# A change to a kernel

A Trainium2 kernel in raw Bass. Each change is traced through the code before it is run; then its result is given, and at the end why.

## The inputs

From the reference program:

~~~python
D_MODEL = 1024
BATCH = 1
SEQ = 512
DEPTH = 2
N_META = 16
HG_HEADS = 8
HG_KDIM = 128
HG_VDIM = 128
HG_WIDTH = HG_HEADS * HG_VDIM
HG_QK_WIDTH = HG_HEADS * HG_KDIM
CHUNK = 16
AT_HEADS = 8
AT_HEAD_DIM = 64
AT_WIDTH = AT_HEADS * 2 * AT_HEAD_DIM
MIX_WIDTH = HG_WIDTH + AT_WIDTH
Q_BLOCK = 128
ROPE_THETA = 10000.0
NORM_EPS = 1e-6
F_FLOOR = 1e-30
IN_COLS = (HG_QK_WIDTH, HG_QK_WIDTH, HG_QK_WIDTH, HG_WIDTH, HG_WIDTH,
           AT_WIDTH, AT_WIDTH, AT_WIDTH, AT_WIDTH)
IN_WIDTH = 9216
kernel_name = "hymba_hgrn2_diffattn_encoder"
_drawn_inputs = setup_inputs
def setup_inputs(seed: int = 0) -> dict:
    key = jax.random.key(seed)
    ks = jax.random.split(key, 10)
    f32 = jnp.float32
    return {
        "x": jax.random.normal(ks[0], (BATCH, SEQ, D_MODEL), f32),
        "meta_tokens": jax.random.normal(ks[1], (N_META, D_MODEL), f32),
        "norm_g": 1.0 + 0.02 * jax.random.normal(ks[2], (DEPTH, D_MODEL), f32),
        "w_in": jax.random.normal(ks[3], (DEPTH, D_MODEL, IN_WIDTH), f32) * D_MODEL ** -0.5,
        "hg_lb_logits": jax.random.normal(ks[4], (DEPTH, 2, HG_QK_WIDTH), f32),
        "hg_norm_g": 1.0 + 0.02 * jax.random.normal(ks[5], (DEPTH, HG_VDIM), f32),
        "diff_lambda": 0.1 * jax.random.normal(ks[6], (DEPTH, 4, AT_HEAD_DIM), f32),
        "diff_subln_g": 1.0 + 0.02 * jax.random.normal(ks[7], (DEPTH, 2 * AT_HEAD_DIM), f32),
        "w_out": jax.random.normal(ks[8], (DEPTH, MIX_WIDTH, D_MODEL), f32) * MIX_WIDTH ** -0.5,
        "final_norm_g": 1.0 + 0.02 * jax.random.normal(ks[9], (D_MODEL,), f32),
    }
def setup_inputs(seed=0):
    import zlib
    import numpy as np
    out = dict(_drawn_inputs(seed))
    spreads = {}
    factors = {'hg_norm_g': 4.737, 'diff_subln_g': 6.23, 'final_norm_g': 2.855}
    for name, (base, spread) in spreads.items():
        noise = np.random.default_rng([zlib.crc32(name.encode()), seed]).standard_normal(out[name].shape)
        drawn = base * np.exp(spread * noise) if base else spread * noise
        out[name] = jnp.asarray(drawn.astype(out[name].dtype))
    for name, factor in factors.items():
        out[name] = (out[name] * factor).astype(out[name].dtype)
    return out
~~~

## The kernel

This version passes the check below. Parts that the changes do not touch are left out, as marked.

~~~python
import math
from contextlib import ExitStack
import concourse.bass as bass
import numpy as np
from concourse import mybir
P = 128
DEPTH = 2
D_MODEL = 1024
N_META = 16
SEQ = 512
T = N_META + SEQ
HALF = T // 2
HG_HEADS = 8
AT_HEADS = 8
AT_HEAD_DIM = 64
HEADS = HG_HEADS + AT_HEADS
KT = D_MODEL // P
IN_TILES = 9216 // P
OUT_TILES = D_MODEL // P
NORM_EPS = 1e-6
F_FLOOR = 1e-30
ROPE_THETA = 10000.0
N_CHUNKS = SEQ // P
LEVELS = 8
META_LEVELS = 5
HG_TILES = ("zf", "zb", "q", "v", "g")
AT_TILES = ("aq", "ak", "av", "ag")
STAGE_USE = {"zf": 0, "zb": 1, "g": 2, "aq": 0, "ak": 1, "ag": 2}
TOTALS_AT = {}
_at = 0
for _m in (2, 4, 8, 16, 32, 64, 128):
    TOTALS_AT[_m] = _at
    _at += T // _m
TOTALS = _at
def layer_units():
    units = []
    for c in range(HEADS):
        units += [(what, c, i, c - 1) for i, what in enumerate(HG_TILES if c < HG_HEADS else AT_TILES)]
        if c == HG_HEADS + 1:
            units += [("outA", c, j, c - 1) for j in range(OUT_TILES)]
    return units + [("outB", HEADS, j, HEADS - 1) for j in range(OUT_TILES)]
UNITS = layer_units()
LAYER_UNITS = len(UNITS)
FIRST_UNIT = {c: next(i for i, u in enumerate(UNITS) if u[1] == c and u[0] != "outA") for c in range(HEADS)}
OUT_A_END = max(i for i, u in enumerate(UNITS) if u[0] == "outA") + 1
OUT_B = LAYER_UNITS - OUT_TILES
TURN_KEYS = LEVELS + 1
HG_STEPS = LEVELS + 5
AT_STEPS = 2 * 6 + 1
DECAY_STEP = TURN_KEYS + 1
STACK_STEP = 2 * 5 - 1
HG_FEED = (2, 3, 3, 3, 3, 3, 4, 4, 3, 3, 3, 4, 2)
AT_FEED = (3, 3, 3, 2, 2, 3, 2, 3, 2, 3, 2, 2, 2)
EARLY_K = KT - 1
EARLY_FED = EARLY_K + 4
STACK_AFTER = {FIRST_UNIT[c] + (12 if c == HG_HEADS + 1 else 6): c - HG_HEADS for c in range(HG_HEADS, HEADS)}
def steps_of(c):
    return HG_STEPS if c < HG_HEADS else AT_STEPS
def mix_step(c):
    return HG_STEPS - 2 if c < HG_HEADS else 3
def share_fed(c, s):
    shares = HG_FEED if c < HG_HEADS else AT_FEED
    return sum(shares[:s + 1]) / sum(shares)
def fed_units(c):
    fed = [i for i, u in enumerate(UNITS) if u[3] == c]
    return fed[0], fed[-1] + 1
def pieces_by(c, s):
    if s < 0:
        return 0
    first, last = fed_units(c)
    pieces = EARLY_FED if c == HEADS - 1 else (last - first) * KT
    return round(share_fed(c, s) * pieces)
def units_after(c, s):
    first, _ = fed_units(c)
    if c == HEADS - 1:
        return range(0)
    return range(first + pieces_by(c, s - 2) // KT, first + pieces_by(c, s - 1) // KT)
def units_left(c):
    return units_after(c, steps_of(c)) if c >= 0 else ()
def units_followed(c, s):
    def spread_out(c):
        return c > HG_HEADS
    last = steps_of(c) - 1
    if not spread_out(c):
        units = [*units_after(c, s)]
    elif s % 2 == 1:
        units = [*units_after(c, s - 2), *units_after(c, s - 1)]
    else:
        units = []
    if s == 1 and c > 0:
        end = steps_of(c - 1)
        late = [i for t in (end - 2, end - 1) for i in units_after(c - 1, t)] if spread_out(c - 1) else []
        units = [*late, *units_left(c - 1), *units]
    return units
def encoder_trunk(nc, x_t, w_units, norm_g, lb_logits, hg_gain, lambdas, at_gain, final_g,
                  level_masks, identity, rope, out_t):
    f32 = mybir.dt.float32
    f32r = mybir.dt.float32r
    i32 = mybir.dt.int32
    ALU = mybir.AluOpType
    ACT = mybir.ActivationFunctionType
    X = mybir.AxisListType.X
    N_RAW = 2
    N_CUT = 3
    ctx = ExitStack()
    with ctx:
        def sb(name, shape, dt=f32):
            return ctx.enter_context(nc.sbuf_tensor(name, shape, dt))
        def sem(name):
            return ctx.enter_context(nc.semaphore(name))
# ... lines 111 to 134 left out
        decay = sb("decay", [P, 4, T])
# ... lines 136 to 162 left out
        proj = [ctx.enter_context(nc.psum_tensor(f"proj{i}", [P, 2, 512], f32)) for i in range(2)]
        pair = ctx.enter_context(nc.psum_tensor("pair", [P, 2, 512], f32))
        main = ctx.enter_context(nc.psum_tensor("main", [P, 512], f32))
        meta = ctx.enter_context(nc.psum_tensor("meta", [P, 512], f32))
# ... lines 167 to 177 left out
        decay_set = sem("decay_set")
        qk_ready = sem("qk_ready")
# ... lines 180 to 208 left out
        h_sq = sem("h_sq")
        h_sq_added = sem("h_sq_added")
        h_sq_summed = sem("h_sq_summed")
        u_ready = sem("u_ready")
# ... lines 213 to 227 left out
        def chunk(c):
            return slice(N_META + c * P, N_META + (c + 1) * P)
        def evac_count(t):
            return t // 2 + 1
        def squares(j):
            return slice((j % N_CHUNKS) * P, (j % N_CHUNKS + 1) * P)
        def two(ap):
            return ap.rearrange("p (h n) -> p h n", h=2)
        def block_half(x, m, half):
            first = 0 if m < N_META else N_META
            return x[:, :, first:T].rearrange("p a (b h m) -> p a b h m", h=2, m=m)[:, :, :, half, :]
        def block_totals(a, m, half):
            n = (T if m <= N_META else SEQ) // m
            skip = 1 if m == N_META else 0
            src = gate_f[:, a, 0:T] if m == 1 else \
                totals[:, a, TOTALS_AT[m] + skip:TOTALS_AT[m] + n]
            return src.rearrange("p a (b h) -> p a b h", h=2)[:, :, :, half]
        def u_out(k):
            if k < 4:
                return decay[:, k, N_META:T]
            return qkk[:, (k - 4) // 2, (k - 4) % 2, N_META:T]
        block = ctx.enter_context(nc.Block())
        @block.sync
        def _(sp):
            def stack_other(a):
                sp.wait_ge(stack_hi, 4 * (a + 1))
                for comp, rows in enumerate(comps):
                    sp.dma_start(k_stack[comps[1 - comp], comp, :].bitcast(f32),
                                 k_stack[rows, comp, :].bitcast(f32)).then_inc(stacked, 16)
                sp.wait_ge(stack_lo, 4 * a + 2)
                for comp, rows in enumerate(comps):
                    sp.dma_start(q_stack[comps[1 - comp], comp, :].bitcast(f32), gate_f[rows, 2, :])\
                        .then_inc(stacked, 16)
# ... lines 261 to 268 left out
                                     (lam_in[:, :, :, :], lambdas)):
                        sp.dma_start(dst, src).then_inc(consts_in, 16)
                if u >= N_RAW:
                    sp.wait_ge(lo_cut, u - N_RAW + 1)
                sp.dma_start(w_raw[:, u % N_RAW, :, :], w_units[u]).then_inc(raw_in[u % N_RAW], 16)
                if u % LAYER_UNITS in STACK_AFTER:
                    stack_other(u // LAYER_UNITS * AT_HEADS + STACK_AFTER[u % LAYER_UNITS])
            for k in range(KT):
                sp.wait_ge(out_ready, k + 1)
                sp.dma_start(out_t[k], u_out(k)).then_inc(out_stored, 16)
            sp.wait_ge(out_stored, 16 * KT)
        @block.gpsimd
        def _(pool):
            pool.memset(ones[:, :], 1.0).then_inc(ones_set, 1)
            pool.memset(eps_count[:, :], D_MODEL * NORM_EPS).then_inc(ones_set, 1)
            pool.memset(o_sums[:, :], 0.0).then_inc(ones_set, 1)
            pool.memset(minus_half[:, :], -0.5).then_inc(ones_set, 1)
            def cut_low(u):
                pool.wait_ge(hi_cut, u + 1)
                pool.tensor_tensor(w_lo[:, u % N_CUT, :, :], w_raw[:, u % N_RAW, :, :],
                                   w_hi[:, u % N_CUT, :, :].bitcast(f32), ALU.subtract)\
                    .then_inc(lo_cut, 1)
            def set_decay(l, c):
                g = l * HG_HEADS + c
                if g > 0:
                    pool.wait_ge(qk_ready, 10 * g)
                pool.memset(decay[:, 1, :], 1.0).then_inc(decay_set, 1)
                pool.memset(decay[:, 3, :], 1.0).then_inc(decay_set, 1)
            def invert_rms(n):
                pool.wait_ge(sq_ready, n + 1)
                if n > 0:
                    pool.wait_ge(o_scaled, n)
                pool.tensor_scalar(o_inv[:, :], o_sums[:, :], P * NORM_EPS, None, ALU.add)\
                    .then_inc(pool_step, 1)
                pool.wait_ge(pool_step, n + 1)
                pool.tensor_tensor(o_inv[:, :], o_inv[:, :], minus_half[:, :], ALU.pow)\
                    .then_inc(o_inv_ready, 1)
            def cut_mixed(n):
                pool.wait_ge(mix_hi_ready, n + 1)
                pool.tensor_tensor(mix_lo[:, n % 8, :], mixed_t[:, :],
                                   mix_hi[:, n % 8, :].bitcast(f32), ALU.subtract)\
                    .then_inc(mix_lo_ready, 1)
            for u in range(N_CUT):
                cut_low(u)
            for l in range(DEPTH):
                base = l * LAYER_UNITS
                def follow(units):
                    for i in units:
                        if base + i + N_CUT < DEPTH * LAYER_UNITS:
                            cut_low(base + i + N_CUT)
                follow(range(len(HG_TILES)))
                set_decay(l, 0)
                for c in range(HEADS):
                    n = l * HEADS + c
                    for s in range(steps_of(c)):
                        if s == mix_step(c) and c > 0:
                            cut_mixed(n - 1)
                        if s == DECAY_STEP and c + 1 < HG_HEADS:
                            set_decay(l, c + 1)
                        follow(units_after(c, s))
                    invert_rms(n)
                    follow(units_left(c))
                cut_mixed(l * HEADS + HEADS - 1)
                follow(range(OUT_B, LAYER_UNITS))
        @block.scalar
        def _(act):
            own = [0]
            first_squares = [0]
            def step(ins):
                own[0] += 1
                ins.then_inc(act_step, 1)
                return own[0]
            def cut_high(u):
                act.wait_ge(raw_in[u % N_RAW], 16 * (u // N_RAW + 1))
                if u >= N_CUT:
                    act.wait_ge(unit_done, u - N_CUT + 1)
                act.activation(w_hi[:, u % N_CUT, :, :], w_raw[:, u % N_RAW, :, :], ACT.Copy)\
                    .then_inc(hi_cut, 1)
            def square_h(n, k):
                if n == 0:
                    act.wait_ge(x_in[k], 16)
                else:
                    t = (n - 1) * LAYER_UNITS + OUT_B + k
                    act.wait_ge(evacuated[t % 2], evac_count(t))
                if k >= 4:
                    act.wait_ge(h_sq_added, n * (KT - 1) + max(k - 4, 1))
                act.activation(decay[:, k % 4, :], h[:, k, :], ACT.Square).then_inc(h_sq, 1)
            def root(n):
                act.wait_ge(h_sq_summed, n + 1)
                act.activation(two(sq[:, :]), pair[:, :, both], ACT.Sqrt, bias=eps_count[:, :])\
                    .then_inc(root_ready, 1)
            def load_root_table():
                step(act.activation(warm[:, :], eps_count[:, :], ACT.Sqrt))
            def set_decay(l, c):
                g = l * HG_HEADS + c
                act.wait_ge(stage_read, 3 * (l * HEADS + c) + 2)
                if g > 0:
                    act.wait_ge(qk_ready, 10 * g)
                act.activation(decay[:, 0:4:2, :], gate_f[:, 0:2, :], ACT.Copy).then_inc(decay_set, 1)
                act.activation(gate_f[:, 2, :], gate_f[:, 0, :], ACT.Copy).then_inc(decay_set, 1)
            def cut_u(l):
                for k in range(KT):
                    act.wait_ge(u_ready, l * KT + k + 1)
                    act.activation(u_hi[:, k, :], qk_dec[:, (k % 4) // 2, k % 2, :], ACT.Copy)\
                        .then_inc(u_hi_ready, 1)
            def evacuate(l, i):
                what, c, j, _ = UNITS[i]
                t = l * LAYER_UNITS + i
                src = proj[t % 2][:, :, both]
                if what in ("outA", "outB"):
                    act.wait_ge(unit_done, t + 1)
                else:
                    act.wait_ge(unit_done, t + 1)
                    use = (l * HEADS + c) * 3 + STAGE_USE.get(what, 0)
                    if what in HG_TILES and l * HG_HEADS + c > 0:
                        act.wait_ge(k_scaled, 2 * (l * HG_HEADS + c))
                    if what not in ("q", "v", "av") and use >= 2:
                        act.wait_ge(stage_read, use - 1)
                    a, b = two(stage[:, use % 2, 0, :]), two(stage[:, use % 2, 1, :])
                    done = evacuated[t % 2]
                    if what in ("zf", "zb"):
                        d = 0 if what == "zf" else 1
                        row = d * HG_HEADS + c
                        if t == 0:
                            act.wait_ge(bounds_ready, 1)
                        step(act.activation(a, src, ACT.Sigmoid))
                        act.activation(b, src, ACT.Sigmoid, scale=-1.0).then_inc(done, 1)
                        act.wait_ge(done, evac_count(t))
                        act.activation(qkk[:, c % 2, 1 + d, :], stage[:, use % 2, 1, :], ACT.Copy,
                                       scale=one_minus_lb[:, l, row:row + 1]).then_inc(k_scaled, 1)
                    elif what == "q":
                        act.activation(two(qkk[:, c % 2, 0, :]), src, ACT.Copy).then_inc(done, 1)
                    elif what in ("v", "av"):
                        act.activation(two(v_t[:, :]), src, ACT.Copy).then_inc(done, 1)
                    elif what in ("g", "ag"):
                        if what == "g":
                            step(act.activation(a, src, ACT.Sigmoid))
                        else:
                            step(act.activation(a, src, ACT.Tanh, scale=0.5))
                        act.activation(b, src, ACT.Copy).then_inc(done, 1)
                    else:
                        act.activation(a, src, ACT.Copy,
                                       scale=AT_HEAD_DIM ** -0.5 if what == "aq" else 1.0)\
                            .then_inc(done, 1)
                if t + N_CUT < DEPTH * LAYER_UNITS:
                    cut_high(t + N_CUT)
            def copy_v(n):
                act.wait_ge(v_turned, n + 1)
                step(act.activation(v_main[:, :, :], main[:, :].rearrange("p (c n) -> p c n", c=4), ACT.Copy))
                act.activation(v_meta[:, :], meta[0:N_META, 0:P], ACT.Copy).then_inc(v_ready, 1)
            def scale_output(n):
                act.wait_ge(o_inv_ready, n + 1)
                for j in range(N_CHUNKS + 1):
                    rows = P if j < N_CHUNKS else N_META
                    ins = act.activation(o_rows[0:rows, j, :], o_rows[0:rows, j, :], ACT.Copy,
                                         scale=o_inv[0:rows, j:j + 1])
                    if j < N_CHUNKS:
                        step(ins)
                    else:
                        ins.then_inc(o_scaled, 1)
            def copy_diagonal(g):
                act.wait_ge(level_done, g * LEVELS + 1)
                act.activation(score[:, :, :], pair[:, 0, :].rearrange("p (c n) -> p c n", c=N_CHUNKS),
                               ACT.Copy).then_inc(level_read, 1)
            def hgrn(l, c, s):
                n, g = l * HEADS + c, l * HG_HEADS + c
                if s == 1:
                    copy_diagonal(g)
                if s == 2 and c > 0:
                    scale_output(n - 1)
                if s == TURN_KEYS:
                    copy_v(n)
                    act.wait_ge(k_turned, 2 * g + 1)
                    act.activation(cols[:, 0:4, :], pair[:, 0, :].rearrange("p (c n) -> p c n", c=4),
                                   ACT.Copy).then_inc(k_ready, 1)
                if s == TURN_KEYS + 1:
                    act.wait_ge(k_turned, 2 * g + 2)
                    step(act.activation(cols[:, 4:7, :],
                                        pair[:, 1, 0:3 * P].rearrange("p (c n) -> p c n", c=3), ACT.Copy))
                    act.activation(cols[0:N_META, 7, :], meta[0:N_META, 0:P], ACT.Copy)\
                        .then_inc(k_ready, 1)
                if s == HG_STEPS - 1:
                    if n > 0:
                        act.wait_ge(o_turned, 2 * n)
# ... lines 453 to 466 left out
            def attend(l, c, s):
                n, a = l * HEADS + c, l * AT_HEADS + c - HG_HEADS
                i, comp = s // 2, s % 2
                if i < 5:
                    rows = P if i < 4 else N_META
                    if comp == 0 and i >= 2:
                        act.wait_ge(p_ready, a * 5 + i - 1)
                    act.wait_ge(max_ready, a * 10 + 2 * i + comp + 1)
# ... lines 475 to 477 left out
                if s == 1:
                    copy_v(n)
                if comp == 0 and 2 <= i < 7:
                    j = i - 2
                    rows = P if j < 4 else N_META
# ... lines 483 to 498 left out
                    if j == 0:
                        first_squares[0] = own[0]
                if comp == 1 and 1 <= i < 6:
                    j = i - 1
                    rows = P if j < 4 else N_META
# ... lines 504 to 509 left out
            def stack_high(l, c):
                a = l * AT_HEADS + c - HG_HEADS
                act.wait_ge(stage_read, 3 * (l * HEADS + c) + 2)
                for i, stack in enumerate((q_stack, k_stack)):
                    for comp, rows in enumerate(comps):
                        act.activation(stack[rows, comp, :], gate_f[rows, i, :], ACT.Copy)\
                            .then_inc(stack_hi, 1)
            def round_mixed(l, c):
                n = l * HEADS + c
                if c >= HG_HEADS:
                    act.wait_ge(unit_done, l * LAYER_UNITS + OUT_A_END)
                act.wait_ge(mixed, n + 1)
                act.activation(mix_hi[:, c % 8, :], mixed_t[:, :], ACT.Copy).then_inc(mix_hi_ready, 1)
            act.wait_ge(ones_set, 4)
            load_root_table()
            for k in range(KT):
                square_h(0, k)
            cut_high(0)
            root(0)
            for u in range(1, N_CUT):
                cut_high(u)
            for l in range(DEPTH):
                cut_u(l)
                if l == 0:
                    act.wait_ge(lb_max, 1)
                    act.activation(lb_work[:, 0:2, :], lb_work[:, 0:2, :], ACT.Exp).then_inc(lb_exp, 1)
                    act.wait_ge(lb_max, 2)
                    act.activation(lam_sum[:, :, :], lam_sum[:, :, :], ACT.Exp).then_inc(lb_exp, 1)
                for i in range(len(HG_TILES)):
                    evacuate(l, i)
                set_decay(l, 0)
                for c in range(HEADS):
                    for s in range(steps_of(c)):
                        (hgrn if c < HG_HEADS else attend)(l, c, s)
                        if s == STACK_STEP and HG_HEADS <= c + 1 < HEADS:
                            stack_high(l, c + 1)
                        if s == mix_step(c) and c > 0:
                            round_mixed(l, c - 1)
                        if s == DECAY_STEP and c + 1 < HG_HEADS:
                            set_decay(l, c + 1)
                        for i in [*(units_left(c - 1) if s == 0 else ()), *units_after(c, s)]:
                            evacuate(l, i)
                round_mixed(l, HEADS - 1)
                act.wait_ge(act_step, own[0])
                load_root_table()
                for i in range(OUT_B, LAYER_UNITS):
                    evacuate(l, i)
                    square_h(l + 1, i - OUT_B)
                root(l + 1)
        @block.vector
        def _(dve):
            own = [0]
            def step(ins):
                own[0] += 1
                ins.then_inc(dve_step, 1)
                return own[0]
            def after(w):
                dve.wait_ge(dve_step, w)
            def prepare_lower_bounds():
                dve.wait_ge(consts_in, 16 * 8)
                w = step(dve.tensor_tensor(lb_work[:, 2, :], lb[:, 0, :], lb[:, 1, :], ALU.max))
                after(w)
                step(dve.tensor_tensor(lb_work[:, 0, :], lb[:, 0, :], lb_work[:, 2, :], ALU.subtract))
                dve.tensor_tensor(lb_work[:, 1, :], lb[:, 1, :], lb_work[:, 2, :], ALU.subtract)\
                    .then_inc(lb_max, 1)
                w = step(dve.tensor_tensor(lam_prod[:, :, :], lam_in[:, :, 0, :], lam_in[:, :, 1, :],
                                           ALU.mult))
                after(w)
                dve.tensor_reduce(lam_sum[:, :, :].rearrange("p a b -> p (a b)"), lam_prod[:, :, :],
                                  axis=X, op=ALU.add).then_inc(lb_max, 1)
                dve.wait_ge(lb_exp, 1)
                w = step(dve.tensor_tensor(lb_work[:, 2, :], lb_work[:, 0, :], lb_work[:, 1, :], ALU.add))
                after(w)
                w = step(dve.reciprocal(lb_work[:, 3, :], lb_work[:, 2, :]))
                after(w)
                step(dve.tensor_tensor(lb_work[:, 0, :], lb_work[:, 0, :], lb_work[:, 3, :], ALU.mult))
                w = step(dve.tensor_tensor(lb_work[:, 1, :], lb_work[:, 1, :], lb_work[:, 3, :], ALU.mult))
                after(w)
                w = step(dve.tensor_tensor(lb_work[:, 2, :], lb_work[:, 0, :], lb_work[:, 1, :], ALU.add))
                after(w)
                step(dve.tensor_tensor(lb[:, 0, :], lb_work[:, 0, :], lb_work[:, 0, :], ALU.subtract))
                w = step(dve.tensor_tensor(lb[:, 1, :], lb_work[:, 2, :], lb_work[:, 0, :], ALU.subtract))
                after(w)
                dve.tensor_scalar(one_minus_lb[:, :, :], lb[:, :, :], -1.0, 1.0, ALU.mult, ALU.add)\
                    .then_inc(bounds_ready, 1)
                dve.wait_ge(bounds_ready, 1)
                dve.wait_ge(lb_exp, 2)
                for l in range(DEPTH):
                    init = 0.8 - 0.6 * math.exp(-0.3 * l)
                    w = step(dve.tensor_tensor(lam[:, l:l + 1], lam_sum[:, l, 0:1], lam_sum[:, l, 1:2],
                                               ALU.subtract))
                    after(w)
                    step(dve.tensor_scalar(lam[:, l:l + 1], lam[:, l:l + 1], -1.0, -init, ALU.mult, ALU.add))
                    step(dve.tensor_scalar(g_at[:, l:l + 1], g_at[:, l:l + 1],
                                           math.sqrt(P) * (1.0 - init) * 0.5, None, ALU.mult))
                step(dve.tensor_scalar(g_hg[:, :], g_hg[:, :], math.sqrt(P), None, ALU.mult))
                w = step(dve.tensor_scalar(g_final[:, :], g_final[:, :], math.sqrt(D_MODEL), None, ALU.mult))
                after(w)
            def add_squares(n, k):
                dve.wait_ge(h_sq, n * KT + k + 1)
                if k > 1:
                    dve.wait_ge(h_sq_added, n * (KT - 1) + k - 1)
                dve.tensor_tensor(sq[:, :], decay[:, 0, :] if k == 1 else sq[:, :], decay[:, k % 4, :],
                                  ALU.add).then_inc(h_sq_added, 1)
            def invert_roots(n):
                dve.wait_ge(root_ready, n + 1)
                after(step(dve.reciprocal(sq[:, :], sq[:, :])))
            def norm_u(l):
                invert_roots(l)
                for k in range(KT + 1):
                    if k < KT:
                        if k >= 4:
                            dve.wait_ge(u_lo_ready, l * KT + k - 4 + 1)
                        dve.scalar_tensor_tensor(qk_dec[:, (k % 4) // 2, k % 2, :], h[:, k, :],
                                                 g_in[:, l, k:k + 1], sq[:, :], ALU.mult, ALU.mult)\
                            .then_inc(u_ready, 1)
                    if k > 0:
                        j = k - 1
                        dve.wait_ge(u_hi_ready, l * KT + j + 1)
                        dve.tensor_tensor(u_lo[:, j, :], qk_dec[:, (j % 4) // 2, j % 2, :],
                                          u_hi[:, j, :].bitcast(f32), ALU.subtract)\
                            .then_inc(u_lo_ready, 1)
            def norm_out():
                invert_roots(DEPTH)
                for k in range(KT):
                    dve.scalar_tensor_tensor(u_out(k), h[:, k, N_META:T], g_final[:, k:k + 1],
                                             sq[:, N_META:T], ALU.mult, ALU.mult).then_inc(out_ready, 1)
            def follow(l, i):
                what, c, j, _ = UNITS[i]
                t = l * LAYER_UNITS + i
                n = l * HEADS + c
                if what in ("outA", "outB"):
                    dve.wait_ge(unit_done, t + 1)
                    dve.tensor_tensor(two(h[:, j, :]), two(h[:, j, :]), proj[t % 2][:, :, both], ALU.add)\
                        .then_inc(evacuated[t % 2], 1)
                    return
                if what in ("q", "v", "av"):
                    return
                use = n * 3 + STAGE_USE[what]
                dve.wait_ge(evacuated[t % 2], evac_count(t))
                if use:
                    dve.wait_ge(stage_read, use)
                a, b = stage[:, use % 2, 0, :], stage[:, use % 2, 1, :]
                if what in ("zf", "zb"):
                    d = 0 if what == "zf" else 1
                    row = d * HG_HEADS + c
                    oml = one_minus_lb[:, l, row:row + 1]
                    w = step(dve.tensor_scalar(a, a, oml, lb[:, l, row:row + 1], ALU.mult, ALU.add))
                    after(w)
                    dve.tensor_scalar(gate_f[:, d, :], a, F_FLOOR, None, ALU.max)\
                        .then_inc(stage_read, 1)
                elif what == "g":
                    dve.tensor_tensor(gates[:, c % 2, :], a, b, ALU.mult).then_inc(stage_read, 1)
                elif what == "ag":
                    dve.scalar_tensor_tensor(gates[:, c % 2, :], a, 1.0, b, ALU.add, ALU.mult)\
                        .then_inc(stage_read, 1)
                else:
                    d = 0 if what == "aq" else 1
                    w = step(dve.stream_shuffle(b, a, [r ^ 1 for r in range(32)]))
                    after(w)
                    step(dve.tensor_tensor(a, a, cos_sin[:, 0, :], ALU.mult))
                    w = step(dve.tensor_tensor(b, b, cos_sin[:, 1, :], ALU.mult))
                    after(w)
                    if c > HG_HEADS:
                        dve.wait_ge(stack_lo, 4 * (l * AT_HEADS + c - HG_HEADS))
                    dve.tensor_tensor(gate_f[:, d, :], a, b, ALU.add).then_inc(stage_read, 1)
            def stack_low(a):
                for i, stack in enumerate((q_stack, k_stack)):
                    for comp, rows in enumerate(comps):
                        dve.wait_ge(stack_hi, 4 * a + 2 * i + comp + 1)
                        low = gate_f[rows, 2, :] if i == 0 else k_low[rows, :]
                        dve.tensor_tensor(low, gate_f[rows, i, :], stack[rows, comp, :].bitcast(f32),
                                           ALU.subtract).then_inc(stack_lo, 1)
            def copy_level(g, lv):
                dve.wait_ge(level_done, g * LEVELS + lv + 1)
                src = pair[:, lv % 2, :].rearrange("p (c n) -> p c n", c=N_CHUNKS)
                dve.wait_ge(level_read, g * LEVELS + lv)
                mask = masks[:, lv - 1, :].unsqueeze(1).to_broadcast([P, N_CHUNKS, P])
                dve.copy_predicated(score[:, :, :], mask, src).then_inc(level_read, 1)
            def copy_meta_levels(g):
                dve.wait_ge(level_done, g * LEVELS + META_LEVELS)
                w = step(dve.tensor_copy(score_meta[:, :], meta[0:N_META, 0:N_META]))
                for lv in range(1, META_LEVELS):
                    after(w)
                    ins = dve.copy_predicated(score_meta[:, :], masks[0:N_META, lv - 1, 0:N_META],
                                              meta[0:N_META, lv * N_META:(lv + 1) * N_META])
                    if lv < META_LEVELS - 1:
                        w = step(ins)
                    else:
                        ins.then_inc(meta_read, 1)
            last_decay = {}
            def level_products(g, c, lv):
                m = 2 ** (lv - 1)
                qkk_c, dst = qkk[:, c % 2, :, :], qk_dec[:, lv % 2, :, :]
                if lv == 1:
                    if c > 0:
                        dve.wait_ge(o_done, g)
                    dve.wait_ge(decay_set, 4 * (g + 1))
                if lv >= 2:
                    dve.wait_ge(level_done, g * LEVELS + lv - 1)
                    after(last_decay["second"])
                step(dve.tensor_tensor(block_half(dst, m, 1), block_half(qkk_c[:, 0:3:2, :], m, 1),
                                       block_half(decay[:, 0:2, :], m, 1), ALU.mult))
                if lv >= 2:
                    after(last_decay["first"])
                dve.tensor_tensor(block_half(dst, m, 0), block_half(qkk_c[:, 0:2, :], m, 0),
                                  block_half(decay[:, 2:4, :], m, 0), ALU.mult).then_inc(qk_ready, 1)
                if lv >= 2:
                    after(last_decay["totals"])
                first = 0 if m < N_META else N_META
                n_pairs = (T - first) // (2 * m)
                out_at = TOTALS_AT[2 * m]
                last_decay["totals"] = step(dve.tensor_tensor(
                    totals[:, :, out_at:out_at + n_pairs],
                    block_totals(slice(0, 3), m, 0), block_totals(slice(0, 3), m, 1), ALU.mult))
                def spread(a, half):
                    t = block_totals(a, m, half)
                    return t.unsqueeze(3).to_broadcast([P, 2, n_pairs, m])
                second = block_half(decay[:, 0:2, :], m, 1)
                last_decay["second"] = step(dve.tensor_tensor(second, second, spread(slice(0, 2), 0), ALU.mult))
                firsts = block_half(decay[:, 2:4, :], m, 0)
                last_decay["first"] = step(dve.tensor_tensor(firsts, firsts, spread(slice(1, 3), 1), ALU.mult))
            def chain_back(g):
                dve.wait_ge(kv_done, 2 * g + 1)
                w = step(dve.tensor_copy(state_b[:, 3, :], pair[:, 0, 3 * P:4 * P]))
                at = TOTALS_AT[P]
                for j in (2, 1, 0):
                    after(w)
                    w = step(dve.scalar_tensor_tensor(state_b[:, j, :], state_b[:, j + 1, :],
                                                      totals[:, 1, at + j:at + j + 1],
                                                      pair[:, 0, j * P:(j + 1) * P], ALU.mult, ALU.add))
            def chain_forward(g):
                dve.wait_ge(kv_done, 2 * g + 2)
                w = step(dve.tensor_copy(state_f[:, 0, :], pair[:, 1, 0:P]))
# ... lines 744 to 753 left out
            def scale_output(n):
                dve.wait_ge(o_inv_ready, n + 1)
                rows = o_rows[:, 0:N_CHUNKS, :]
                step(dve.tensor_tensor(rows, rows, o_inv[:, 0:N_CHUNKS].unsqueeze(2)
                                       .to_broadcast([P, N_CHUNKS, P]), ALU.mult))
                rows = o_rows[0:N_META, N_CHUNKS, :]
                dve.tensor_scalar(rows, rows, o_inv[0:N_META, N_CHUNKS:N_CHUNKS + 1], None, ALU.mult)\
                    .then_inc(o_scaled, 1)
            def gate_main(l, c):
                n = l * HEADS + c
                gain = g_hg[:, l:l + 1] if c < HG_HEADS else g_at[:, l:l + 1]
                dve.wait_ge(o_turned, 2 * n + 1)
                dve.wait_ge(stage_read, 3 * n + 3)
                if n > 0:
                    dve.wait_ge(mix_lo_ready, n)
                step(dve.scalar_tensor_tensor(mixed_t[:, N_META:T], main[:, :], gain,
                                              gates[:, c % 2, N_META:T], ALU.mult, ALU.mult))
            def gate_meta(l, c):
                gain = g_hg[:, l:l + 1] if c < HG_HEADS else g_at[:, l:l + 1]
                dve.wait_ge(o_turned, 2 * (l * HEADS + c) + 2)
                dve.scalar_tensor_tensor(mixed_t[:, 0:N_META], meta[:, 0:N_META], gain,
                                         gates[:, c % 2, 0:N_META], ALU.mult, ALU.mult).then_inc(mixed, 1)
            def hgrn(l, c, s):
                n, g = l * HEADS + c, l * HG_HEADS + c
                if s == 0:
                    dve.wait_ge(k_scaled, 2 * (g + 1))
                    dve.tensor_tensor(qk_dec[:, 0, 1, :], qkk[:, c % 2, 1, :], qkk[:, c % 2, 2, :],
                                      ALU.add).then_inc(qk_ready, 1)
                elif s < LEVELS:
                    level_products(g, c, s)
                    if s >= 3:
                        copy_level(g, s - 2)
                    if s - 2 == META_LEVELS - 1:
                        copy_meta_levels(g)
                elif s == LEVELS:
                    dve.wait_ge(level_done, g * LEVELS + 7)
                    after(last_decay["first"])
                    dve.tensor_tensor(qk_dec[:, 0, :, :], qkk[:, c % 2, 0:3:2, :], decay[:, 0:2, :],
                                      ALU.mult).then_inc(qk_ready, 1)
                    copy_level(g, LEVELS - 2)
                elif s == TURN_KEYS:
                    copy_level(g, LEVELS - 1)
                    dve.tensor_tensor(qk_dec[:, 1, :, :], qkk[:, c % 2, 0:2, :], decay[:, 2:4, :],
                                      ALU.mult).then_inc(qk_ready, 1)
                    if c > 0:
                        gate_main(l, c - 1)
                elif s == TURN_KEYS + 1:
                    chain_back(g)
                elif s == TURN_KEYS + 2:
                    chain_forward(g)
                    if c > 0:
                        gate_meta(l, c - 1)
            def row_max(a, i, comp):
                rows = P if i < 4 else N_META
                dve.wait_ge(s_done, a * 10 + 2 * i + comp + 1)
                dve.tensor_reduce(neg_max[0:rows, i % 2, comp:comp + 1], pair[0:rows, :, both],
                                  axis=mybir.AxisListType.XY, op=ALU.max, negate=True)\
                    .then_inc(max_ready, 1)
            def attend(l, c, s):
# ... lines 813 to 816 left out
                if s == 1:
                    scale_output(l * HEADS + c - 1)
                elif s == 2:
                    gate_main(l, c - 1)
                    gate_meta(l, c - 1)
                if comp == 0 and 1 <= i < 6:
                    j = i - 1
                    r = slice(0, P if j < 4 else N_META)
                    dve.wait_ge(exp_done, a * 10 + 2 * j + 2)
                    w = step(dve.reciprocal(row_inv[r, j % 2, :], row_sum[r, j % 2, :]))
                    after(w)
                    w = step(dve.scalar_tensor_tensor(row_inv[r, j % 2, 1:2], row_inv[r, j % 2, 1:2],
                                                      lam[r, l:l + 1], row_sum[r, j % 2, 0:1],
                                                      ALU.mult, ALU.mult))
                    if j >= 2:
                        dve.wait_ge(p_turned, a * 5 + j - 1)
                    after(w)
                    e0, e1 = decay[r, 2 * (j % 2), :], decay[r, 2 * (j % 2) + 1, :]
                    dve.scalar_tensor_tensor(qk_dec[r, j % 2, 0, :], e1, row_inv[r, j % 2, 1:2], e0,
                                             ALU.mult, ALU.add).then_inc(p_ready, 1)
            for k in range(1, KT):
                add_squares(0, k)
            dve.wait_ge(gain_in, 16)
            for k in range(KT):
                dve.wait_ge(x_in[k], 16)
            after(step(dve.tensor_scalar(g_in[:, :, :], g_in[:, :, :], math.sqrt(D_MODEL), None, ALU.mult)))
            for l in range(DEPTH):
                norm_u(l)
                if l == 0:
                    prepare_lower_bounds()
                for i in range(len(HG_TILES)):
                    follow(l, i)
                for c in range(HEADS):
                    for s in range(steps_of(c)):
                        (hgrn if c < HG_HEADS else attend)(l, c, s)
                        if s == STACK_STEP + 1 and HG_HEADS <= c + 1 < HEADS:
                            stack_low(l * AT_HEADS + c + 1 - HG_HEADS)
                        for i in units_followed(c, s):
                            follow(l, i)
                scale_output(l * HEADS + HEADS - 1)
                gate_main(l, HEADS - 1)
                gate_meta(l, HEADS - 1)
                for k in range(KT):
                    follow(l, OUT_B + k)
                    if k > 1:
                        add_squares(l + 1, k - 1)
                add_squares(l + 1, KT - 1)
            norm_out()
        @block.tensor
        def _(pe):
            def piece(l, i, k):
                what, c, j, _ = UNITS[i]
                t = l * LAYER_UNITS + i
                if k == 0:
                    pe.wait_ge(lo_cut, t + 1)
                    if t >= 2:
                        pe.wait_ge(evacuated[t % 2], evac_count(t - 2))
                    if what == "outA":
                        pe.wait_ge(mix_lo_ready, l * HEADS + HG_HEADS)
                if i == OUT_B:
                    pe.wait_ge(mix_lo_ready, l * HEADS + HG_HEADS + k + 1)
                if i == 0:
# ... lines 879 to 881 left out
                for w, x, p in ((wh, hi, 0), (wh, lo, 1), (wl, hi, 2)):
                    for n, cols_n in enumerate(halves):
                        ins = pe.matmul(proj[t % 2][:, n, both], w, x[:, k, cols_n],
                                        start=(k == 0 and p == 0), stop=(k == KT - 1 and p == 2))
                if k == KT - 1:
                    ins.then_inc(unit_done, 1)
            def feed(l, c, s):
                first, _ = fed_units(c)
                in_unit = EARLY_K if c == HEADS - 1 else KT
                for q in range(pieces_by(c, s - 1), pieces_by(c, s)):
                    piece(l, first + q // in_unit, q % in_unit)
            def sum_squares(n):
                if n == 0:
                    pe.wait_ge(ones_set, 4)
                pe.wait_ge(h_sq_added, (n + 1) * (KT - 1))
                for b, cols_n in enumerate(halves):
                    ins = pe.matmul(pair[:, b, both], ones[:, :], sq[:, cols_n], start=True, stop=True)
                ins.then_inc(h_sq_summed, 1)
            def turn_v(l, c):
                if l == 0 and c == 0:
                    pe.wait_ge(consts_in, 16 * 8)
                t = l * LAYER_UNITS + FIRST_UNIT[c] + (3 if c < HG_HEADS else 2)
                pe.wait_ge(evacuated[t % 2], evac_count(t))
                if l * HEADS + c > 0:
                    pe.wait_ge(o_taken, l * HEADS + c)
                for j in range(N_CHUNKS):
                    pe.transpose(main[:, j * P:(j + 1) * P], v_t[:, chunk(j)], ident[:, :])
                pe.transpose(meta[0:N_META, 0:P], v_t[:, 0:N_META], ident[:, :]).then_inc(v_turned, 1)
            def level(g, c, lv):
                pe.wait_ge(qk_ready, g * 10 + lv + 1)
                if lv >= 2:
                    pe.wait_ge(level_read, g * LEVELS + lv - 1)
                q = qkk[:, c % 2, 0, :] if lv == 0 else qk_dec[:, lv % 2, 0, :]
                k = qk_dec[:, lv % 2, 1, :]
                if lv < META_LEVELS:
                    pe.matmul(meta[0:N_META, lv * N_META:(lv + 1) * N_META], k[:, 0:N_META],
                              q[:, 0:N_META], start=True, stop=True)
                for j in range(N_CHUNKS):
                    ins = pe.matmul(pair[:, lv % 2, j * P:(j + 1) * P], k[:, chunk(j)], q[:, chunk(j)],
                                    start=True, stop=True)
                ins.then_inc(level_done, 1)
            def turn_main(n):
                pe.wait_ge(o_scaled, n + 1)
                for j in range(N_CHUNKS):
                    ins = pe.transpose(main[:, j * P:(j + 1) * P], o_rows[:, j, :], ident[:, :])
                ins.then_inc(o_turned, 1)
            def turn_meta(n):
                pe.transpose(meta[:, 0:N_META], o_rows[0:N_META, N_CHUNKS, :], ident[0:N_META, 0:N_META])\
                    .then_inc(o_turned, 1)
            def hgrn(l, c, s):
                n, g = l * HEADS + c, l * HG_HEADS + c
                if 1 <= s <= LEVELS:
                    if s == 1 and n > 0:
                        pe.wait_ge(o_taken, n)
                        if c > 0:
                            pe.wait_ge(states_ready, g)
                    level(g, c, s - 1)
                    if s == LEVELS:
                        pe.wait_ge(meta_read, g + 1)
                        turn_v(l, c)
                elif s == TURN_KEYS:
                    pe.wait_ge(qk_ready, g * 10 + 9)
                    pe.wait_ge(level_read, g * LEVELS + 7)
# ... lines 945 to 949 left out
                    if c > 0:
                        turn_main(n - 1)
                elif s == TURN_KEYS + 1:
                    pe.wait_ge(qk_ready, g * 10 + 10)
                    pe.wait_ge(level_read, g * LEVELS + 8)
# ... lines 955 to 962 left out
                    ins.then_inc(kv_done, 1)
                elif s == TURN_KEYS + 2:
                    pe.wait_ge(k_ready, 2 * g + 2)
                    pe.matmul(pair[:, 1, 0:P], cols[0:N_META, 7, :], v_meta[:, :], start=True, stop=True)
# ... lines 967 to 970 left out
                    if c > 0:
                        turn_meta(n - 1)
                elif s == HG_STEPS - 1:
                    pe.wait_ge(states_ready, g + 1)
                    if c > 0:
# ... lines 976 to 988 left out
            def attend(l, c, s):
# ... lines 990 to 1010 left out
                if s == 2:
                    pe.wait_ge(v_ready, n + 1)
                    turn_main(n - 1)
                    turn_meta(n - 1)
                if comp == 0 and 2 <= i < 7:
                    j = i - 2
                    rows = P if j < 4 else N_META
# ... lines 1018 to 1021 left out
                    pe.matmul(meta[0:rows, 0:P], cols[0:N_META, 4, 0:rows], v_meta[:, :],
                              start=False, stop=True).then_inc(pv_done, 1)
                if comp == 1 and 1 <= i < 6:
                    j = i - 1
                    rows = P if j < 4 else N_META
# ... lines 1027 to 1037 left out
            for l in range(DEPTH):
                for i in range(len(HG_TILES)):
                    for k in range(KT):
                        piece(l, i, k)
                for c in range(HEADS):
                    for s in range(steps_of(c)):
                        (hgrn if c < HG_HEADS else attend)(l, c, s)
                        feed(l, c, s)
# ... lines 1046 to 1054 left out
def packed_weights(w_in, w_out):
    units = np.empty((DEPTH * LAYER_UNITS, P, KT, P), w_in.dtype)
    turn = np.arange(P).reshape(2, 2, 32).transpose(0, 2, 1).reshape(P)
    group = {"q": 0, "zf": 1, "zb": 2, "v": 3, "g": 4, "aq": 5, "ak": 6, "av": 7, "ag": 8}
    for l in range(DEPTH):
        for i, (what, c, j, _) in enumerate(UNITS):
# ... lines 1061 to 1063 left out
            else:
                at = group[what] * D_MODEL + (c % HG_HEADS) * P
                tile = w_in[l][:, at:at + P]
                if what in ("aq", "ak"):
                    tile = tile[:, turn]
            units[l * LAYER_UNITS + i] = tile.reshape(KT, P, P).transpose(1, 0, 2)
    return units
def constants():
    s, t = np.meshgrid(np.arange(P), np.arange(P), indexing="ij")
    level = np.zeros((P, P), np.int64)
    for lv in range(1, LEVELS):
        level[(s ^ t) >= 2 ** (lv - 1)] = lv
    masks = np.stack([(level == lv) for lv in range(1, LEVELS)], axis=1).astype(np.int32)
    inv = np.float32(ROPE_THETA) ** (-np.arange(0, AT_HEAD_DIM, 2, dtype=np.float32) / np.float32(AT_HEAD_DIM))
    ang = np.arange(T, dtype=np.float32)[None, :] * inv.astype(np.float32)[:, None]
    rope = np.empty((P, 2, T), np.float32)
    row = np.arange(P)
    pair = (row % AT_HEAD_DIM) // 2
    rope[:, 0] = np.cos(ang)[pair]
    rope[:, 1] = np.sin(ang)[pair] * np.where(row % 2 == 0, -1.0, 1.0)[:, None]
    return masks, np.eye(P, dtype=np.float32), rope
def kernel(x, meta_tokens, norm_g, w_in, hg_lb_logits, hg_norm_g, diff_lambda, diff_subln_g,
           w_out, final_norm_g):
# ... lines 1087 to 1109 left out
    args = [nc.dram_tensor(k, v.shape, mybir.dt.from_np(v.dtype), kind="ExternalInput").ap()
            for k, v in arrays.items()]
    out = nc.dram_tensor("out_t", (KT, P, SEQ), mybir.dt.float32, kind="ExternalOutput").ap()
    encoder_trunk(nc, *args, out)
    r = run_bass_kernel_spmd(nc, [arrays], core_ids=[0])
    return r.results[0]["out_t"].reshape(D_MODEL, SEQ).T.reshape(1, SEQ, D_MODEL)
~~~

## The check

Each version is built for the chip and then run in the instruction-level simulator with its race detector on. The run must end, and the outputs must be finite and agree with the reference within bounds. A version can fail by a data race, a semaphore race, a deadlock, NaN or inf, wrong values, a read of memory that it has not written, or a refusal by the build. The simulator fills memory that was never written with NaN and refuses most reads of bytes that still belong to an earlier tile. The race detector takes semaphore waits and drains, with what follows from them, as order. Queue order serves between TensorE's matmuls and transposes, except in the row-tile case below; on another engine it does not order a compute instruction's write after an earlier compute instruction's read, whatever the distance. It also counts as data races, when nothing orders them, two engines on one PSUM bank and 32-partition quadrant, reads included; two matmuls from different row tiles of one tiling mode into one bank and quadrant; and two Pool instructions in which different Q7 cores both read or both write the same 16 partitions, the cores being counted from each operand's start partition. A wait on an engine's compute instruction covers its earlier compute instructions. Most reads of SBUF or PSUM bytes last written under another tensor's name are refused, padding included.

## Change 1, to the kernel above

~~~diff
--- before.py
+++ after.py
@@ -48,7 +48,6 @@
 HG_STEPS = LEVELS + 5
 AT_STEPS = 2 * 6 + 1
 DECAY_STEP = TURN_KEYS + 1
-STACK_STEP = 2 * 5 - 1
 HG_FEED = (2, 3, 3, 3, 3, 3, 4, 4, 3, 3, 3, 4, 2)
 AT_FEED = (3, 3, 3, 2, 2, 3, 2, 3, 2, 3, 2, 2, 2)
 EARLY_K = KT - 1
@@ -58,6 +57,8 @@
     return HG_STEPS if c < HG_HEADS else AT_STEPS
 def mix_step(c):
     return HG_STEPS - 2 if c < HG_HEADS else 3
+def stack_step(c):
+    return HG_STEPS - 2 if c < HG_HEADS else 2 * 5 - 1
 def share_fed(c, s):
     shares = HG_FEED if c < HG_HEADS else AT_FEED
     return sum(shares[:s + 1]) / sum(shares)
@@ -80,8 +81,10 @@
 def units_followed(c, s):
     def spread_out(c):
         return c > HG_HEADS
-    last = steps_of(c) - 1
-    if not spread_out(c):
+    if c == HG_HEADS - 1:
+        first = fed_units(c)[0]
+        units = {TURN_KEYS: [first], TURN_KEYS + 1: [first + 1, first + 2]}.get(s, [])
+    elif not spread_out(c):
         units = [*units_after(c, s)]
     elif s % 2 == 1:
         units = [*units_after(c, s - 2), *units_after(c, s - 1)]
@@ -292,6 +295,8 @@
                 g = l * HG_HEADS + c
                 if g > 0:
                     pool.wait_ge(qk_ready, 10 * g)
+                if c == 0:
+                    pool.wait_ge(h_sq_added, (l + 1) * (KT - 1))
                 pool.memset(decay[:, 1, :], 1.0).then_inc(decay_set, 1)
                 pool.memset(decay[:, 3, :], 1.0).then_inc(decay_set, 1)
             def invert_rms(n):
@@ -316,8 +321,8 @@
                     for i in units:
                         if base + i + N_CUT < DEPTH * LAYER_UNITS:
                             cut_low(base + i + N_CUT)
+                set_decay(l, 0)
                 follow(range(len(HG_TILES)))
-                set_decay(l, 0)
                 for c in range(HEADS):
                     n = l * HEADS + c
                     for s in range(steps_of(c)):
@@ -537,11 +542,12 @@
                     act.activation(lam_sum[:, :, :], lam_sum[:, :, :], ACT.Exp).then_inc(lb_exp, 1)
                 for i in range(len(HG_TILES)):
                     evacuate(l, i)
-                set_decay(l, 0)
+                    if i == 2:
+                        set_decay(l, 0)
                 for c in range(HEADS):
                     for s in range(steps_of(c)):
                         (hgrn if c < HG_HEADS else attend)(l, c, s)
-                        if s == STACK_STEP and HG_HEADS <= c + 1 < HEADS:
+                        if s == stack_step(c) and HG_HEADS <= c + 1 < HEADS:
                             stack_high(l, c + 1)
                         if s == mix_step(c) and c > 0:
                             round_mixed(l, c - 1)
@@ -698,7 +704,7 @@
                     else:
                         ins.then_inc(meta_read, 1)
             last_decay = {}
-            def level_products(g, c, lv):
+            def level_products(g, c, lv, copied=None):
                 m = 2 ** (lv - 1)
                 qkk_c, dst = qkk[:, c % 2, :, :], qk_dec[:, lv % 2, :, :]
                 if lv == 1:
@@ -714,6 +720,8 @@
                     after(last_decay["first"])
                 dve.tensor_tensor(block_half(dst, m, 0), block_half(qkk_c[:, 0:2, :], m, 0),
                                   block_half(decay[:, 2:4, :], m, 0), ALU.mult).then_inc(qk_ready, 1)
+                if copied is not None:
+                    copy_level(g, copied)
                 if lv >= 2:
                     after(last_decay["totals"])
                 first = 0 if m < N_META else N_META
@@ -780,8 +788,8 @@
                     dve.tensor_tensor(qk_dec[:, 0, 1, :], qkk[:, c % 2, 1, :], qkk[:, c % 2, 2, :],
                                       ALU.add).then_inc(qk_ready, 1)
                 elif s < LEVELS:
-                    level_products(g, c, s)
-                    if s >= 3:
+                    level_products(g, c, s, copied=s - 2 if s >= META_LEVELS else None)
+                    if 3 <= s < META_LEVELS:
                         copy_level(g, s - 2)
                     if s - 2 == META_LEVELS - 1:
                         copy_meta_levels(g)
@@ -844,12 +852,14 @@
                 norm_u(l)
                 if l == 0:
                     prepare_lower_bounds()
-                for i in range(len(HG_TILES)):
+                for i in range(len(HG_TILES) - 1):
                     follow(l, i)
                 for c in range(HEADS):
                     for s in range(steps_of(c)):
                         (hgrn if c < HG_HEADS else attend)(l, c, s)
-                        if s == STACK_STEP + 1 and HG_HEADS <= c + 1 < HEADS:
+                        if c == 0 and s == 1:
+                            follow(l, len(HG_TILES) - 1)
+                        if s == stack_step(c) + 1 and HG_HEADS <= c + 1 < HEADS:
                             stack_low(l * AT_HEADS + c + 1 - HG_HEADS)
                         for i in units_followed(c, s):
                             follow(l, i)
~~~

### Trace

1. The hunks, in order.
 - `STACK_STEP` becomes `stack_step(c)`: 11 for c<8, otherwise 9.
 - `units_followed`: head 7 gets a fixed schedule, the first fed unit at step 9 and the next two at step 10. The unused `last` goes.
 - Pool `set_decay`: for c==0, a wait on `h_sq_added` is added. The call moves before `follow(range(5))`.
 - ACT `set_decay(l, 0)` moves to just after `evacuate(l, 2)`. `stack_high` uses `stack_step(c)`.
 - DVE `level_products` gains `copied`, so `copy_level` for s = 5, 6, 7 runs after the second `qk_ready` product.
 - DVE `follow(l, 4)` (g of head 0) moves to c=0, s=1. `stack_low` uses `stack_step(c) + 1`.

2. Head 7 schedule: is every unit still followed once? `fed_units(7)` covers aq, ak, av, ag of head 8, 32 pieces. The cumulative `HG_FEED` is 2, 5, 8, 11, 14, 17, 21, 25, 28, 31, 34, 38, 40, so `pieces_by(7, s)` is 2, 4, 6, 9, 11, 14, 17, 20, 22, 25, 27, 30, 32. ACT evacuates aq at s=4, ak at s=7, av at s=10, and ag through `units_left(7)` at c=8, s=0. DVE now follows aq at 9, ak and av at 10 (av returns at once), and ag at c=8, s=1, because `units_left(7)` is `range(first+3, first+4)`. The trailing `if s == 1 and c > 0` still applies to c=7, so g of head 7 is kept. Each appears once, in order.

3. Can the late aq and ak follows block ACT? For l=0, aq is use 24 (needs `stage_read` 23), ak use 25 (needs 24, g of head 7, followed at c=7 s=1), ag use 26 (needs 25, aq followed at s=9). ACT asks for 25 only at c=8, s=0. PE waits on `evacuated`, which ACT raises for these units, and on `lo_cut`, which Pool raises behind ACT's `hi_cut`. No cycle.

4. `stack_high` at c=7, s=11 waits `stage_read` 26 for l=0, reached by DVE's ak follow at s=10. DVE gets there after `chain_back`, which needs `kv_done` 2g+1 from PE step 10; its printed partners are DVE step 9 and ACT step 9, all before ACT step 11. `stack_low` at step 12 exists, since HG_STEPS is 13, and waits on `stack_hi` from ACT step 11. In its reads of `gate_f`, the DVE writes are ordered through `stage_read`, ACT, `stack_hi`.

5. Could SP starve the weights while waiting in `stack_other`? For head 8 it blocks after loading FIRST_UNIT[8]+6. ACT's cut after av is unit +5, at step 10; unit +6 is cut at c=8, s=0 and is already loaded. Unit +7 is needed only after evacuation of +4 in c=8, later than both stack steps. PE in c=7 needs units up to +3. No deadlock. The stack reads in `attend` are partly left out; they are not judged here. The DMA waits on `stack_hi` and `stack_lo` are unchanged.

6. Does aq's later write to `gate_f[:, 0, :]` collide with head 7? Head 7 reads it in ACT `set_decay` (covered by the `decay_set` wait at level 1) and in the level-1 totals on DVE, whose step is awaited at level 2 by `after(last_decay["totals"])`. Both precede step 9.

7. Pool `set_decay(l, 0)` early: could it overwrite squares in `decay[:, 1]` or `decay[:, 3]`? For l=0 it waits `h_sq_added` 7; for l=1 it waits 14 plus `qk_ready` 80. The last `add_squares` of each group waits `h_sq` for its eighth square, so ACT's writes and DVE's reads are both behind the wait, and the attention uses of `decay` are earlier still on those engines. The increments are DVE's alone, chained within a group, and the next group starts many waits later, so no other increment can meet it.

8. Does Pool deadlock there in l=1? Before it, Pool's follows of l=0, the last being `follow(range(OUT_B, LAYER_UNITS))`, cut low parts up to unit 2 of layer 1, and all outB units. Reaching 14 needs only those outB units, ACT squares and DVE adds. For l=0 the squares need x, `ones_set` 4, which Pool raises first, and from k=4 on DVE's earlier additions. Closed.

9. ACT `set_decay(l, 0)` after i=2 waits `stage_read` 3·16l+2, zf and zb followed. DVE follows both from already finished evacuations; its l=0 bounds work takes `lb_exp`, raised earlier by ACT. The `decay[:, 0:4:2]` writes follow every `add_squares`, since those DVE reads precede the awaited `stage_read`. `decay_set` gives two from each engine per g, and the next group's additions wait `qk_ready` 10(g+1), past DVE's wait on 4(g+1).

10. Removing g's follow from before s=0 drops two DVE waits: `evacuated` for g, and `stage_read` 2. Who now orders q? DVE s=0 waits `k_scaled` 2(g+1), which ACT raises before evacuating q, then raises `qk_ready` 10g+1. PE `level(g, 0, 0)` reads `qkk[:, 0, 0, :]` after only that. Is this a race? PE has already issued `piece(l, 4, 0)`, which waits `evacuated[t % 2] >= evac_count(t - 2)`. With t=4 this is `evacuated[0] >= 2`, unit 2, which is q. In l=1, t−2 is again q. The read is ordered by that PE wait.

11. DVE's own read of q at s=1 follows `decay_set` 4(g+1), whose ACT increments come after q's evacuation; a wait on an engine's compute instruction covers its earlier compute instructions. The same wait covers `gate_f[:, 0:3]` for the totals: ACT waited `stage_read` for zb. DVE's s=0 write to `qk_dec[:, 0, 1, :]` comes after the `u_lo` reads: the zf follow already waited on an evacuation of a full unit 0. The exact PE waits on `u_lo` are in left-out lines of `piece`, and that order is not altered, since zf and zb are still followed first.

12. g of head 0 at s=1: use 2 waits `stage_read` 2. ACT's zb of head 1 (use 4) needs `stage_read` 3. Head 1's units are first followed at s=3, after it. `gates[:, 0, :]` is first read in c=1. Order kept.

13. `copied`: at s=5, `copy_level(g, 3)` waits `level_done` 8g+4, already waited at the top of `level_products`. At 6 and 7 it copies 4 and 5; 8 and 9 do 6 and 7; 3 and 4 do 1 and 2. Level 0 is ACT's. All eight `level_read` increments remain in order. At s=5 PE may start level 5 into `pair[:, 1]` only at `level_read` 8g+4, raised by this copy, so no bank is shared. At s=6 `copy_meta_levels` waits `level_done` 8g+5, and levels 5 to 7 do not write `meta`. The copy leaves `last_decay` untouched.

14. No operand shape or tensor is new. The riskiest new access is PE's level-0 read of q without the former g follow, closed by `pe.wait_ge(evacuated[t % 2], evac_count(t - 2))` in unit 4. The other moved accesses are closed by waits such as `h_sq_added`, `decay_set`, `stage_read`, `stack_hi`, `level_done` and `level_read`. The forecast is a pass; the remaining doubt lies in the left-out lines of `attend` around the later stacks.

Verdict before the run: it passes the check (chance of passing: 89 in 100).

### Result

The version passed the check.

## Why change 1 passed

A near version failed with a data race:

~~~text
RaceCondition: Single-core race (core 0)
WRITE(decay) without proper synchronization with prior op READ(decay) which is DVE instruction #924, but this WRITE is only synchronized with DVE instructions through #923.
Prior Instruction I-5995 : DVE TensorTensor wait:S[h_sq_added]>=11 out=[dt.float32@mixed_t_set:[[528, 128], [1, 528]]] in=[dt.float32@mixed_t_set:[[528, 128], [1, 528]], dt.float32@decay_set+528:[[2112, 128], [1, 528]]] op=AluOpType.add  update:S[h_sq_added]++1
Current Instruction I-855 :  PL Memset wait:S[qk_ready]>=80 out=[dt.float32@decay_set+528:[[2112, 128], [1, 528]]] mode=Const constant=1065353216  update:S[decay_set]++1
~~~

From that version to this one:

~~~diff
--- before.py
+++ after.py
@@ -296,4 +296,6 @@
                 if g > 0:
                     pool.wait_ge(qk_ready, 10 * g)
+                if c == 0:
+                    pool.wait_ge(h_sq_added, (l + 1) * (KT - 1))
                 pool.memset(decay[:, 1, :], 1.0).then_inc(decay_set, 1)
                 pool.memset(decay[:, 3, :], 1.0).then_inc(decay_set, 1)
~~~

It could most easily have broken in Pool's `set_decay(l, 0)`, now issued before `follow(range(len(HG_TILES)))`. For l=1 its old wait, `qk_ready` 80, is met by head 7 of layer 0, long before the out-projection squares fill `decay`.

The near version's message shows the gap. The read waiting `h_sq_added` >= 11 is `add_squares(1, 5)`, since 7 + 5 - 1 = 11, and 5 % 4 = 1 selects `decay[:, 1, :]`. The memset of that slice waited only `qk_ready` >= 80 and was ordered just through DVE #923; the read is #924.

The only differing lines add, under `if c == 0:`, `pool.wait_ge(h_sq_added, (l + 1) * (KT - 1))`, which waits for 14 at l=1, the last addition of that group, and so covers every read of `decay`.

In the earlier kernel the old position, after `follow(range(len(HG_TILES)))`, protected it. `cut_low` of layer 1's unit 3 waits on `hi_cut`. ACT raises that after `root(1)`, which follows PE's wait for `h_sq_added` 14. At l=0 the initial `cut_low` calls give the same cover through `root(0)`.

The deciding rule comes from the check's statement and the message: a compute write needs a path of semaphore waits or drains from another engine's earlier reads of the same bytes. The code supplies that path.

On a chip. No chip run of this version is shown, and a pass in the simulator leaves that open.

The trace in hindsight. The forecast was right. Step 7 decided it: it asked whether the early memset could overwrite squares and closed it with the waits 7 and 14. Step 14 ranked PE's read of q as riskiest, although the near run shows the memset was the exposed access; the q closure, `evacuated[0]` at 2, recounts correctly. Step 6 named the level-1 totals but not the two `spread` products that also read `gate_f`; `after(last_decay["second"])` and `after(last_decay["first"])` at level 2 cover them. Step 11 touched left-out waits of `piece`, step 5 left-out `attend` lines, and both said so. The pass settles those doubts for the simulator only.

To carry over. When a buffer-initialising write moves ahead of other work on its engine, list the waits in the work it jumped over, and check that its remaining waits still cover the last reader of the buffer's previous use in every layer.
